# A change to a kernel

A Trainium2 kernel in Tile. Each change is traced through the code before it is run; then its result is given, and at the end why.

## The inputs

From the reference program:

~~~python
D_MODEL = 2048
BATCH = 1
SEQ = 512
DEPTH = 1
CHUNK = 64
EPS = 1e-6
MIN_FORGET = 1e-30
A_VAL = 128
A_KEY = 128
A_VW = D_MODEL // 2
A_HEADS = A_VW // A_VAL
A_KW = A_HEADS * A_KEY
B_WIDTH = D_MODEL // 2
B_WINDOWS = (2, 4, 8, 16)
B_GROUPS = len(B_WINDOWS)
B_GW = B_WIDTH // B_GROUPS
IN_SIZES = (A_KW, A_KW, A_VW, A_VW, B_WIDTH, B_WIDTH, D_MODEL, D_MODEL)
IN_COLS = sum(IN_SIZES)
IN_SPLITS = [int(v) for v in np.cumsum(IN_SIZES)[:-1]]
kernel_name = "hybrid_hgrn2_pool_gated_trunk"
_drawn_inputs = setup_inputs
def setup_inputs(seed: int = 0) -> dict:
    key = jax.random.key(seed)
    ks = jax.random.split(key, 16)
    nrm = jax.random.normal
    f32 = jnp.float32
    return {
        "x": nrm(ks[0], (BATCH, SEQ, D_MODEL), f32),
        "c": nrm(ks[1], (BATCH, D_MODEL), f32),
        "w_ada": nrm(ks[2], (DEPTH, D_MODEL, 3 * D_MODEL), f32) * (0.5 * D_MODEL ** -0.5),
        "b_ada": nrm(ks[3], (DEPTH, 3 * D_MODEL), f32) * 0.02,
        "norm_pre": 1.0 + 0.1 * nrm(ks[4], (DEPTH, D_MODEL), f32),
        "norm_post": 1.0 + 0.1 * nrm(ks[5], (DEPTH, D_MODEL), f32),
        "w_in": nrm(ks[6], (DEPTH, D_MODEL, IN_COLS), f32) * D_MODEL ** -0.5,
        "lower_bounds": nrm(ks[7], (DEPTH, A_KW), f32),
        "hgrn_norm": 1.0 + 0.1 * nrm(ks[8], (DEPTH, A_VW), f32),
        "pool_w": nrm(ks[9], (DEPTH, B_GROUPS, B_GW, B_GW), f32) * B_GW ** -0.5,
        "pool_scale": 1.0 + 0.1 * nrm(ks[10], (DEPTH, B_WIDTH), f32),
        "w_proj_a": nrm(ks[11], (DEPTH, A_VW, D_MODEL), f32) * A_VW ** -0.5,
        "w_proj_b": nrm(ks[12], (DEPTH, B_WIDTH, D_MODEL), f32) * B_WIDTH ** -0.5,
        "w_out": nrm(ks[13], (DEPTH, D_MODEL, D_MODEL), f32) * D_MODEL ** -0.5,
    }
def setup_inputs(seed=0):
    import zlib
    import numpy as np
    out = dict(_drawn_inputs(seed))
    spreads = {}
    factors = {}
    for name, (base, spread) in spreads.items():
        noise = np.random.default_rng([zlib.crc32(name.encode()), seed]).standard_normal(out[name].shape)
        drawn = base * np.exp(spread * noise) if base else spread * noise
        out[name] = __import__('jax').numpy.asarray(drawn.astype(out[name].dtype))
    for name, factor in factors.items():
        out[name] = (out[name] * factor).astype(out[name].dtype)
    return out
~~~

## The kernel

This version passes the check below. Lines that stand in the diff are not repeated here, as marked.

~~~python
# ... lines 1 to 4 stand in the diff
from concourse.masks import make_identity
from concourse._compat import with_exitstack
F32 = mybir.dt.float32
F32R = mybir.dt.float32r
I32 = mybir.dt.int32
AF = mybir.ActivationFunctionType
ALU = mybir.AluOpType
P = 128
D = 2048
S = 512
KT = D // P
TT = S // P
NH = 8
EPS = 1e-6
# ... lines 19 to 24 stand in the diff
@with_exitstack
def trunk(ctx, tc, x, c, w_ada, b_ada, norm_pre, norm_post, w_in, lower_bounds, hgrn_norm,
          pool_w, pool_scale, w_proj_a, w_proj_b, w_out, out):
    nc = tc.nc
    x, w_ada, w_in, out = x[0], w_ada[0], w_in[0], out[0]
    pool_w, w_proj_a, w_proj_b, w_out = pool_w[0], w_proj_a[0], w_proj_b[0], w_out[0]
    const = ctx.enter_context(tc.tile_pool(name="const", bufs=1))
    act = ctx.enter_context(tc.tile_pool(name="act", bufs=1))
    ring = ctx.enter_context(tc.tile_pool(name="ring", bufs=1))
    small = ctx.enter_context(tc.tile_pool(name="small", bufs=2))
    dram = ctx.enter_context(tc.tile_pool(name="dram", bufs=1, space=bass.MemoryType.DRAM))
    ps = ctx.enter_context(tc.tile_pool(name="ps", bufs=4, space=bass.MemoryType.PSUM))
    pg = ctx.enter_context(tc.tile_pool(name="pg", bufs=4, space=bass.MemoryType.PSUM))
    def t_h(name, dt=F32R):
        return act.tile([P, S], dt, tag="h", bufs=32, name=name)
    def t_s(name, dt=F32):
        return act.tile([P, S], dt, tag="s", bufs=32, name=name)
    def t_w(name, n=S, dt=F32):
        return act.tile([P, 528], dt, tag="w", bufs=10, name=name)[:, :n]
    def t_ps(name):
        return ps.tile([P, S], F32, tag="ps", name=name)
    def t_pg(name):
        return pg.tile([P, S], F32, tag="pg", name=name)
    last_load = [None]
    def load(dst, src):
        if last_load[0] is None:
            d = nc.sync.dma_start(dst, src)
        else:
            with tc.issue_after(last_load[0]):
# ... lines 54 to 61 stand in the diff
    nc.vector.memset(ones, 1.0)
    ones_v = const.tile([P, P], F32R, name="ones_v")
    nc.vector.tensor_scalar(ones_v, ones, 1.0 / P, None, op0=ALU.mult)
    eps_t = const.tile([P, 1], F32, name="eps_t")
    nc.vector.memset(eps_t, EPS)
    scan_mask = const.tile([P, S], F32, name="scan_mask")
    nc.vector.memset(scan_mask, 1.0)
    nc.vector.memset(scan_mask.rearrange("p (c t) -> p c t", t=CH)[:, :, 0:1], 0.0)
# ... lines 70 to 78 stand in the diff
                                pattern=[[-step, nb], [0, m]], channel_multiplier=1)
# ... lines 80 to 89 stand in the diff
        (R_C, R_NP, c), (R_NP, R_SH, norm_pre), (R_SH, R_LB, b_ada[:, 0:2 * D]),
        (R_LB, R_HN, lower_bounds), (R_HN, R_PS, hgrn_norm), (R_PS, NR, pool_scale),
    ):
        nc.scalar.dma_start(vec_in[r0:r1, :], src.rearrange("o (r p) -> (o r) p", p=P))
    def w_piece(name, src, k0, nk, c0, n, eng=None):
        raw = ring.tile([P, nk, n], F32, tag="raw", bufs=4, name=f"{name}_raw")
        load(raw, src[k0 * P:(k0 + nk) * P, c0:c0 + n].rearrange("(k p) n -> p k n", p=P))
# ... lines 97 to 103 stand in the diff
        last_hi[0] = ins_of(nc.scalar.copy(hi, src))
# ... lines 105 to 113 stand in the diff
    nc.vector.tensor_copy(vec, vp[:, :NR])
    c_act = const.tile([P, KT], F32, name="c_act")
    nc.scalar.activation(c_act, vec[:, R_C:R_NP], AF.Silu)
    lb_raw = vec[:, R_LB:R_HN]
    lb = const.tile([P, NH], F32, name="lb")
    oml = const.tile([P, NH], F32, name="oml")
    lb_e = const.tile([P, NH], F32, name="lb_e")
    lb_r = const.tile([P, NH], F32, name="lb_r")
    lb_m = const.tile([P, NH], F32, name="lb_m")
    nc.vector.tensor_copy(lb_m, lb_raw)
    nc.vector.tensor_sub(lb_e, lb_raw, lb_m)
    nc.scalar.activation(lb_e, lb_e, AF.Exp)
    nc.vector.reciprocal(lb_r, lb_e)
    nc.vector.tensor_mul(lb_e, lb_e, lb_r)
    nc.vector.tensor_sub(lb, lb_e, lb_e)
    nc.vector.tensor_scalar(oml, lb, -1.0, 1.0, op0=ALU.mult, op1=ALU.add)
    ada_acc = {}
    def ada_sum(k, k0, n, src):
        if k < 2:
            ada_acc[k0, k] = t_w(f"ada_acc_{k0}_{k}", n)
        acc = ada_acc[k0, k % 2]
        if k < 2:
            nc.vector.tensor_scalar(acc, src, c_act[:, k:k + 1], None, op0=ALU.mult)
        else:
            nc.vector.scalar_tensor_tensor(acc, src, c_act[:, k:k + 1], acc, op0=ALU.mult, op1=ALU.add)
        if k == KT - 1:
            nc.vector.tensor_add(acc, acc, ada_acc[k0, 0])
            ada_acc[k0] = acc
    def ada(k0, nk, rows=range(KT)):
        n = 2 * nk * P
        for k in rows:
            a = (t_h(f"ada_{k0}_{k}", F32) if k0 < 4 else t_s(f"ada_{k0}_{k}"))[:, :n]
            load(a.rearrange("p (s n) -> p s n", s=2),
                 w_ada[k * P:(k + 1) * P, 0:2 * D].rearrange("p (s n) -> p s n", s=2)[:, :, k0 * P:(k0 + nk) * P])
            ada_sum(k, k0, n, a)
    for kr in range(0, KT, 4):
        a0 = ring.tile([P, 4, 2, P], F32, tag="raw", bufs=4, name=f"ada_0_{kr}")
        for i in range(2):
            load(a0[:, :, i], w_ada[kr * P:(kr + 4) * P, i * D:i * D + P].rearrange("(r p) n -> p r n", p=P))
        for r in range(4):
            ada_sum(kr + r, 0, 2 * P, a0[:, r].rearrange("p s n -> p (s n)"))
    xq = [[t_s(f"x_{t}_{j}") for j in range(4)] for t in range(TT)]
    for t in range(TT):
        for j in range(4):
            load(xq[t][j], x[t * P:(t + 1) * P, j * S:(j + 1) * S])
    def rstd_of(ssum, n, tag, r):
        v = small.tile([P, 1], F32, tag=f"{tag}_v", name=f"{tag}_v")
        r0 = small.tile([P, 1], F32, tag=f"{tag}_r", name=f"{tag}_r")
        y = small.tile([P, 1], F32, tag=f"{tag}_y", name=f"{tag}_y")
        nc.vector.tensor_scalar(v, ssum, 1.0 / n, EPS, op0=ALU.mult, op1=ALU.add)
        nc.scalar.activation(r0, v, AF.Sqrt)
        nc.vector.reciprocal(r0, r0)
        nc.vector.scalar_tensor_tensor(y, r0, r0, v, op0=ALU.mult, op1=ALU.mult)
        nc.vector.tensor_scalar(y, y, -0.5, 1.5, op0=ALU.mult, op1=ALU.add)
        nc.vector.tensor_mul(r, r0, y)
    g_base = const.tile([P, KT], F32, name="g_base")
    nc.vector.scalar_tensor_tensor(g_base, vec[:, R_SC:R_LB], 1.0, vec[:, R_NP:R_SH], op0=ALU.add, op1=ALU.mult)
    warm = small.tile([P, 1], F32, tag="warm", name="warm")
    nc.scalar.activation(warm, lb_e[:, 0:1], AF.Sqrt)
    ssx = const.tile([P, TT, 4], F32, name="ssx")
    rx = const.tile([P, TT], F32, name="rx")
    diag = [const.tile([P, P], F32, name=f"diag_{t}") for t in range(TT)]
    with tc.high_priority():
        for t in range(TT):
            for j in range(4):
                junk = t_w(f"junk_{t}_{j}")
                nc.scalar.activation(junk, xq[t][j], AF.Square, accum_out=ssx[:, t, j:j + 1])
            s1 = small.tile([P, 1], F32, tag="s1", name=f"ssx_{t}")
            nc.vector.reduce_sum(s1, ssx[:, t], axis=mybir.AxisListType.X)
            rstd_of(s1, D, "rx", rx[:, t:t + 1])
            rx_done = nc.vector.tensor_scalar(diag[t], ident, rx[:, t:t + 1], None, op0=ALU.mult)
    hh, hl = [None] * KT, [None] * KT
    def make_h(k0, nk):
        acc = ada_acc[k0]
        mp = t_pg(f"mod_ps_{k0}")
        for i in range(2 * nk):
            nc.tensor.matmul(mp[:, i:i + 1], acc[:, i * P:(i + 1) * P], ones[:, 0:1], start=True, stop=True)
        sh = const.tile([P, nk], F32, name=f"sh_{k0}")
        g = const.tile([P, nk], F32, name=f"g_{k0}")
        for r in range(nk):
            k = k0 + r
            nc.scalar.activation(g[:, r:r + 1], mp[:, nk + r:nk + r + 1], AF.Identity,
                                 scale=vec[:, R_NP + k:R_NP + k + 1], bias=g_base[:, k:k + 1])
            nc.scalar.activation(sh[:, r:r + 1], mp[:, r:r + 1], AF.Identity, bias=vec[:, R_SH + k:R_SH + k + 1])
        for r in range(nk):
            k = k0 + r
            tp = t_pg(f"xT_{k}")
            for t in range(TT):
                o, xs = tp[:, t * P:(t + 1) * P], xq[t][k // 4][:, (k % 4) * P:(k % 4 + 1) * P]
                if k < 4:
                    nc.tensor.matmul(o, xs, diag[t], start=True, stop=True)
                else:
                    nc.tensor.transpose(o, xs, ident)
            hf = t_w(f"hf_{k}")
            nc.scalar.activation(hf, tp, AF.Identity, scale=g[:, r:r + 1], bias=sh[:, r:r + 1])
            hh[k], hl[k] = split(f"h_{k}", hf, t_h, nc.gpsimd)
    def cols(name, src, k0, nk, c0, xh, xl, outs, k_first, k_last, eng=None):
        cols_mm(w_piece(name, src, k0, nk, c0, P * len(outs), eng), k0, nk, xh, xl, outs, k_first, k_last)
    def cols_mm(w, k0, nk, xh, xl, outs, k_first, k_last):
        wh, wl = w
        for m, o in enumerate(outs):
            for r in range(nk):
                k = k0 + r
                mm3(o, wh[:, r, m * P:(m + 1) * P], wl[:, r, m * P:(m + 1) * P],
                    xh[k], xl[k], k == k_first, k == k_last)
    def proj2(name, src, nk, c0, xh, xl, outs):
        for k0 in range(0, nk, 4):
            cols(f"{name}_{k0}", src, k0, 4, c0, xh, xl, outs, 0, nk - 1)
    def in2(name, c0):
        outs = [t_ps(f"{name}_ps0"), t_ps(f"{name}_ps1")]
        proj2(name, w_in, KT, c0, hh, hl, outs)
        return outs
    a_raw, q_t, v_t = [None] * NH, [None] * NH, [[None] * TT for _ in range(2)]
    def evac_f(h, p):
        a_raw[h] = t_s(f"a_{h}")
        nc.scalar.copy(a_raw[h], p)
    def evac_q(h, p):
        q_t[h] = t_s(f"q_{h}")
        nc.scalar.activation(q_t[h], p, AF.Silu)
    def v_half(i):
        outs = [t_ps(f"v_{i}_ps{t}") for t in range(TT)]
        for k0 in range(0, KT, 2):
            wh, wl = w_piece(f"v_{i}_{k0}", w_in, k0, 2, OFF_V + i * S, S)
            for r in range(2):
# ... lines 238 to 246 stand in the diff
                nc.scalar.copy(v_t[i][t], outs[t])
            else:
                nc.vector.tensor_copy(v_t[i][t], outs[t])
    y_dram = [dram.tile([NH, P, S], F32, name="ya_dram"), dram.tile([NH, P, S], F32, name="yb_dram")]
    sz_a = [None] * NH
    o_sb = [None] * NH
    def hgrn(h):
        lb_h, oml_h = lb[:, h:h + 1], oml[:, h:h + 1]
        sg = t_w(f"sg_{h}")
        nc.scalar.activation(sg, a_raw[h], AF.Sigmoid)
        kk = t_w(f"k_{h}")
        nc.scalar.activation(kk, a_raw[h], AF.Sigmoid, scale=-1.0)
        nc.vector.tensor_scalar(kk, kk, oml_h, None, op0=ALU.mult)
        nc.vector.tensor_scalar(sg, sg, oml_h, lb_h, op0=ALU.mult, op1=ALU.add)
        nc.vector.tensor_scalar(sg, sg, MIN_FORGET, None, op0=ALU.max)
        l1 = t_w(f"l1_{h}")
        nc.vector.tensor_scalar(l1, sg, 1.0 / LN_SPLIT, None, op0=ALU.min)
        nc.vector.tensor_scalar(sg, sg, 1.0 / LN_SPLIT, None, op0=ALU.max)
        nc.scalar.activation(l1, l1, AF.Ln, scale=LN_SPLIT)
        nc.scalar.activation(sg, sg, AF.Ln)
        nc.vector.tensor_add(l1, l1, sg)
        v2 = lambda t: t.rearrange("p (b two) -> p b two", two=2)
        kp, qp = t_w(f"kp_{h}"), t_w(f"qp_{h}")
        nc.scalar.activation(v2(kp)[:, :, 0], v2(l1)[:, :, 1], AF.Exp, scale=0.5)
        nc.scalar.activation(v2(kp)[:, :, 1], v2(l1)[:, :, 1], AF.Exp, scale=-0.5)
        q = q_t[h]
        nc.vector.tensor_mul(v2(qp)[:, :, 0], v2(q)[:, :, 0], v2(kp)[:, :, 1])
        nc.vector.tensor_mul(v2(qp)[:, :, 1], v2(q)[:, :, 1], v2(kp)[:, :, 0])
        nc.vector.tensor_mul(kp, kk, kp)
        L = sg
# ... lines 277 to 323 stand in the diff
        nc.vector.tensor_sub(R.rearrange("p (c t) -> p c t", t=CH), Lc[:, :, CH - 1:CH].to_broadcast([P, 8, CH]), Lc)
        nc.scalar.activation(R, R, AF.Exp)
        G = small.tile([P, 2, 8], F32, tag="G", name=f"G_{h}")
        nc.gpsimd.memset(G, 0.0)
        T4 = T.rearrange("p (a b) -> p a b", b=4)
        G4 = G[:, 0].rearrange("p (a b) -> p a b", b=4)
        nc.gpsimd.tensor_copy(G4[:, :, 0], T4[:, :, 1])
        nc.gpsimd.tensor_copy(G4[:, :, 3], T4[:, :, 2])
        nc.gpsimd.tensor_copy(G[:, 1, 2:3], T[:, 3:4])
        nc.gpsimd.tensor_add(G[:, 1, 1:2], G[:, 1, 2:3], T[:, 2:3])
        nc.gpsimd.tensor_add(G[:, 1, 0:1], G[:, 1, 1:2], T[:, 1:2])
        nc.gpsimd.tensor_copy(G[:, 1, 5:6], T[:, 4:5])
# ... lines 336 to 390 stand in the diff
        sz_a[h] = sz
    def finish_a(h):
        y = o_sb[h]
        nc.vector.scalar_tensor_tensor(y, y, vec[:, R_HN + h:R_HN + h + 1], sz_a[h], op0=ALU.mult, op1=ALU.mult)
        nc.gpsimd.dma_start(y_dram[0][h], y)
    pooled = [None] * NH
    def pool_tile(i, p):
        w = WINDOWS[i // 2]
        v = t_w(f"vb_{i}", 528)
        nc.vector.memset(v[:, 0:16], 0.0)
        nc.scalar.copy(v[:, 16:528], p)
        cur, n, lo = v, 1, 0
        while n < w:
            nxt = t_w(f"vb_{i}_{n}", 528)
            lo += n
            nc.vector.tensor_add(nxt[:, lo:528], cur[:, lo:528], cur[:, lo - n:528 - n])
            cur, n = nxt, 2 * n
        if w > 1:
            nc.vector.scalar_tensor_tensor(cur[:, 16:16 + w - 1], cur[:, 16:16 + w - 1], float(w),
                                           inv_pos[:, 0:w - 1], op0=ALU.mult, op1=ALU.mult)
        pl = t_w(f"pl_{i}")
        nc.vector.scalar_tensor_tensor(pl, cur[:, 16:528], 1.0 / w, v[:, 16:528], op0=ALU.mult, op1=ALU.subtract)
        pooled[i] = split(f"pl_{i}", pl, t_s)
    def pool_group(gi, zp):
        hi, lo = w_piece(f"pw_{gi}", pool_w[gi], 0, 2, 0, 256)
        for m in range(2):
            i = 2 * gi + m
            sz = t_w(f"szb_{i}")
            nc.scalar.activation(sz, zp[m], AF.Silu)
            mx = t_pg(f"mix_{i}")
            for k in range(2):
                ph, pl = pooled[2 * gi + k]
                mm3(mx, hi[:, k, m * P:(m + 1) * P], lo[:, k, m * P:(m + 1) * P], ph, pl, k == 0, k == 1)
            y = t_w(f"yb_{i}")
            nc.vector.scalar_tensor_tensor(y, mx, vec[:, R_PS + i:R_PS + i + 1], sz, op0=ALU.mult, op1=ALU.mult)
            nc.gpsimd.dma_start(y_dram[1][i], y)
    gate = [None] * 4
    def gate_rows(j, k):
        if k == 0:
            gate[j] = t_w(f"gate_{j}")
        t = t_w(f"gw_{j}_{k}")
        load(t, w_ada[k * P:(k + 1) * P, 2 * D + j * S:2 * D + (j + 1) * S])
        if k == 0:
            nc.vector.tensor_scalar(gate[j], t, c_act[:, 0:1], None, op0=ALU.mult)
        else:
            nc.vector.scalar_tensor_tensor(gate[j], t, c_act[:, k:k + 1], gate[j], op0=ALU.mult, op1=ALU.add)
    def gate_finish(j):
        acc = gate[j]
        br = t_w(f"bg_{j}")
        load(br[0:1, :], b_ada[:, 2 * D + j * S:2 * D + (j + 1) * S])
        nc.vector.tensor_add(acc[0:1, :], acc[0:1, :], br[0:1, :])
# ... lines 442 to 448 stand in the diff
    gp = nc.gpsimd
    def banks(name):
        return [t_ps(f"{name}_{i}") for i in range(4)], [t_pg(f"{name}_{i}") for i in range(4, 6)]
    saved = {"A": [None] * 6, "B": [None] * 6}
    def w_part(name, k0, k1):
        return [w_piece(f"{name}_{k0}_{i}", w_in, k0, k1 + 1 - k0, c0, n * P, gp)
                for i, (c0, n) in enumerate({"A": A, "B": B}[name])]
    def mm_part(name, w, banks_, k0, k1, k_first, k_last):
        for i in range(2):
            cols_mm(w[i], k0, k1 + 1 - k0, hh, hl, banks_[i], k_first, k_last)
    def spill(name, banks_):
        for i, p in enumerate(banks_[0] + banks_[1]):
            if saved[name][i] is None:
                saved[name][i] = t_s(f"saved_{name}_{i}")
                nc.scalar.copy(saved[name][i], p)
            else:
                nc.vector.tensor_add(saved[name][i], p, saved[name][i])
    def x_scale(j):
        for t in range(TT):
            nc.scalar.activation(xq[t][j], xq[t][j], AF.Copy, scale=rx[:, t:t + 1])
    runs = [("A", (0, 0), (1, 2)), ("B", (0, 0), (1, 2), (3, 4)), ("A", (3, 4), (5, 6)), ("B", (5, 6), (7, 8)),
            ("A", (7, 8), (9, 10)), ("B", (9, 10), (11, 12)), ("A", (11, 12), (13, 14), (15, 15)), ("B", (13, 14), (15, 15))]
    chunks = [(r[0], k0, k1, r[1][0], r[-1][1]) for r in runs for k0, k1 in r[1:]]
    H0, H1 = range(KT // 2), range(KT // 2, KT)
    ada_at = {0: [(1, range(KT))], 1: [(3, H0)], 2: [(3, H1)], 3: [(5, H0)], 4: [(5, H1)], 5: [(7, H0)], 6: [(7, H1)],
              7: [(9, H0)], 8: [(9, H1)], 9: [(11, H0)], 10: [(11, H1)], 11: [(13, H0)], 12: [(13, H1)], 13: [(15, range(KT))]}
    h_at = {0: 0, 1: 1, 3: 3, 5: 5, 7: 7, 9: 9, 11: 11, 13: 13, 14: 15}
    scale_at = {2: 1, 5: 2, 9: 3}
    w_next = w_part("A", 0, 0)
    for n, (name, k0, k1, k_first, k_last) in enumerate(chunks):
        w, w_ins = w_next, last_w[0]
        for k, rows in ada_at.get(n, ()):
            with tc.issue_after(ins_of(rx_done)):
                ada(k, 1 if k == 15 else 2, rows)
        if n + 1 < len(chunks):
            w_next = w_part(*chunks[n + 1][:3])
        if n in h_at:
            with tc.issue_after(w_ins) if n > 1 else nullcontext():
                make_h(h_at[n], 1 if h_at[n] in (0, 15) else 2)
        if n in scale_at:
            with tc.issue_after(last_hi[0]):
                x_scale(scale_at[n])
        if k0 == k_first:
            p = banks(f"g0_{n}")
        mm_part(name, w, p, k0, k1, k_first, k_last)
        if k1 == k_last:
            spill(name, p)
    for i in range(4):
        a_raw[i], a_raw[4 + i] = saved["A"][i], saved["B"][i]
    for i in range(2):
# ... lines 499 to 525 stand in the diff
                gate_rows(i // KT, i % KT)
            if (m + 2) % 8 == 0:
                gate_finish((b * KT + m) // 8)
            for r in range(2):
                sig[b][m + r] = t_s(f"sig{b}_{m + r}")
                nc.scalar.activation(sig[b][m + r], o2[r], AF.Sigmoid)
    yh, yl = [[None] * NH, [None] * NH], [[None] * NH, [None] * NH]
    for b in range(2):
        for k in range(NH):
            y = t_w(f"y{b}_{k}")
            nc.gpsimd.dma_start(y, y_dram[b][k])
            yh[b][k], yl[b][k] = split(f"y{b}_{k}", y, t_h)
    mh, ml = [None] * KT, [None] * KT
    for m in range(0, KT, 2):
        pa = [t_ps(f"pa_{m}"), t_ps(f"pa_{m + 1}")]
        proj2(f"pa{m}", w_proj_a, NH, m * P, yh[0], yl[0], pa)
        pb = [t_pg(f"pb_{m}"), t_pg(f"pb_{m + 1}")]
        proj2(f"pb{m}", w_proj_b, NH, m * P, yh[1], yl[1], pb)
        for r in range(2):
            sa, sb = sig[0][m + r], sig[1][m + r]
            nc.vector.tensor_mul(sa, pa[r], sa)
            nc.vector.tensor_mul(sb, pb[r], sb)
            mg = t_w(f"mg_{m + r}")
            nc.vector.tensor_add(mg, sa, sb)
            mh[m + r], ml[m + r] = split(f"m_{m + r}", mg, t_s)
    og = [[None] * 4 for _ in range(TT)]
    xr = [[None] * 4 for _ in range(TT)]
    ss = [const.tile([P, 4], F32, name=f"ss_{t}") for t in range(TT)]
    def out_cols(j, split_k, done):
        alloc = t_ps if j % 2 == 0 else t_pg
# ... lines 556 to 564 stand in the diff
            for t in range(TT):
                for r in range(2):
                    mm(t, k + r, r, w)
        rest = [(k, piece(k)) for k in range(split_k, KT, 2)]
        for t in range(TT):
            for k, w in rest:
                for r in range(2):
                    mm(t, k + r, r, w)
            junk = t_w(f"ojunk_{j}_{t}")
            nc.scalar.activation(junk, outs[t], AF.Square, accum_out=ss[t][:, j:j + 1])
            og[t][j] = t_h(f"og_{t}_{j}", F32)
            nc.vector.tensor_mul(og[t][j], outs[t], gate[j])
            done(t)
    def finish(t):
        s1 = small.tile([P, 1], F32, tag="s1", name=f"s1_{t}")
        nc.vector.reduce_sum(s1, ss[t], axis=mybir.AxisListType.X)
        ro = small.tile([P, 1], F32, tag="ro", name=f"ro_{t}")
        rstd_of(s1, D, "ro", ro)
        for j in range(4):
            if j == 0:
                nc.gpsimd.tensor_scalar(og[t][j], og[t][j], ro, 1.0, op0=ALU.mult, op1=ALU.mult)
                nc.gpsimd.tensor_add(og[t][j], og[t][j], xr[t][j])
            else:
                nc.vector.scalar_tensor_tensor(og[t][j], og[t][j], ro, xr[t][j], op0=ALU.mult, op1=ALU.add)
            nc.sync.dma_start(out[t * P:(t + 1) * P, j * S:(j + 1) * S], og[t][j])
    for j in range(3):
        out_cols(j, KT, lambda t: None)
    for t in range(TT):
        for j in range(4):
            xr[t][j] = t_h(f"xr_{t}_{j}", F32)
            nc.gpsimd.dma_start(xr[t][j], x[t * P:(t + 1) * P, j * S:(j + 1) * S])
    out_cols(3, KT // 2, finish)
_INS = ["x", "c", "w_ada", "b_ada", "norm_pre", "norm_post", "w_in", "lower_bounds", "hgrn_norm",
        "pool_w", "pool_scale", "w_proj_a", "w_proj_b", "w_out"]
_OUTS = [((1, 512, 2048), "float32")]
def kernel(**inputs):
    import numpy as _np
    import concourse.bacc as _bacc
    import concourse.tile as _tile
    from concourse import mybir as _mybir
    from concourse.bass_utils import run_bass_kernel_spmd as _run
    nc = _bacc.Bacc("TRN2", target_bir_lowering=False, num_devices=1)
    arrays, args = {}, []
    for name in _INS:
        a = _np.ascontiguousarray(inputs[name])
        arrays[f"in_{name}_dram"] = a
        args.append(nc.dram_tensor(f"in_{name}_dram", a.shape, _mybir.dt.from_np(a.dtype), kind="ExternalInput").ap())
    for i, (shape, dtype) in enumerate(_OUTS):
        dt = _mybir.dt.from_np(_np.dtype(dtype))
        args.append(nc.dram_tensor(f"out_{i}_dram", shape, dt, kind="ExternalOutput").ap())
    with _tile.TileContext(nc) as tc:
        trunk(tc, *args)
    r = _run(nc, [arrays], core_ids=[0])
    got = tuple(r.results[0][f"out_{i}_dram"] for i in range(len(_OUTS)))
    return got[0]
~~~

## The check

Each version is built for the chip and then run in the instruction-level simulator with its race detector on. The run must end, and the outputs must be finite and agree with the reference within bounds. A version can fail by a data race, a semaphore race, a deadlock, NaN or inf, wrong values, a read of memory that it has not written, or a refusal by the build. The simulator fills memory that was never written with NaN and refuses most reads of bytes that still belong to an earlier tile. Tile gives a tile its slot at its first write; tiles of one tag take their slots in the order in which the code first writes them, while other ready work may be reordered; a deadlock over slots is found when the kernel is built.

## Change 1, to the kernel above

~~~diff
--- before.py
+++ after.py
@@ -1,4 +1,5 @@
 from contextlib import ExitStack, nullcontext
+from itertools import cycle
 import concourse.bass as bass
 import concourse.tile as tile
 from concourse import mybir
@@ -19,6 +20,8 @@
 MIN_FORGET = 1e-30
 CH = 64
 LN_SPLIT = 2.0**50
+ZA_AT = 8
+D0, D1, D2, D3, D4, D5, D6 = 12, 10, 10, 10, 6, 5, 6
 WINDOWS = (2, 4, 8, 16)
 OFF_Q, OFF_F, OFF_V, OFF_ZA = 0, 1024, 2048, 3072
 OFF_VB, OFF_ZB, OFF_GA, OFF_GB = 4096, 5120, 6144, 8192
@@ -54,8 +57,33 @@
                 d = nc.sync.dma_start(dst, src)
         last_load[0] = ins_of(d)
     last_hi, last_w = [None], [None]
+    turn = cycle((0, 1))
     def ins_of(d):
         return getattr(d, "ins", d)
+    in_order, last_mm = [False], [None]
+    def matmul(o, lhsT, rhs, start, stop):
+        if in_order[0] and last_mm[0] is not None:
+            with tc.issue_after(last_mm[0]):
+                d = nc.tensor.matmul(o, lhsT, rhs, start=start, stop=stop)
+        else:
+            d = nc.tensor.matmul(o, lhsT, rhs, start=start, stop=stop)
+        last_mm[0] = ins_of(d)
+    def transpose(o, src):
+        with tc.issue_after(last_mm[0]):
+            last_mm[0] = ins_of(nc.tensor.transpose(o, src, ident))
+    steps, wait, heads_done = [], [0], []
+    def tick(n=1):
+        wait[0] -= n
+        while steps and wait[0] <= 0:
+            try:
+                wait[0] += next(steps[0])
+            except StopIteration:
+                steps.pop(0)
+        if not steps:
+            wait[0] = 0
+    def finish_heads(n):
+        while steps and len(heads_done) < n:
+            tick(1)
     ident = const.tile([P, P], F32, name="ident")
     make_identity(nc, ident)
     ones = const.tile([P, P], F32, name="ones")
@@ -70,9 +98,8 @@
     inv_pos = const.tile([P, 16], F32, name="inv_pos")
     for i in range(16):
         nc.gpsimd.memset(inv_pos[:, i:i + 1], 1.0 / (i + 1))
-    def band_mask(name, step, lo, hi, m):
-        nb = CH // m
-        t = const.tile([P, CH], F32, name=name)
+    def band_mask(name, step, lo, hi, m, nb):
+        t = const.tile([P, nb * m], F32, name=name)
         nc.gpsimd.memset(t, 1.0)
         v = t.rearrange("p (b r) -> p b r", r=m)
         nc.gpsimd.affine_select(out=v, in_=v, compare_op=ALU.is_ge, fill=0.0, base=-lo,
@@ -80,10 +107,11 @@
         nc.gpsimd.affine_select(out=v, in_=v, compare_op=ALU.is_ge, fill=0.0, base=hi,
                                 pattern=[[step, nb], [0, m]], channel_multiplier=-1)
         return t
-    masks = {m: band_mask(f"mask_{m}", 2 * m, 0, m - 1, m) for m in (2, 4, 8, 16)}
+    masks = {m: [band_mask(f"mask_{m}_{i}", 4 * m, i * m, i * m + m - 1, (3 - i) * m, P // (4 * m)) for i in range(3)]
+             for m in (2, 8)}
     mask_pair = const.tile([P, P], F32, name="mask_pair")
     for i in range(2):
-        nc.gpsimd.tensor_copy(mask_pair.rearrange("p (b two) -> p b two", two=2)[:, :, i], band_mask(f"mask_pair_{i}", 2, 0, i, 1))
+        nc.gpsimd.tensor_copy(mask_pair.rearrange("p (b two) -> p b two", two=2)[:, :, i], band_mask(f"mask_pair_{i}", 2, 0, i, 1, CH))
     vec_in = const.tile([96, P], F32, name="vec_in")
     R_C, R_NP, R_SH, R_SC, R_LB, R_HN, R_PS, NR = 0, 16, 32, 48, 64, 72, 80, 88
     for r0, r1, src in (
@@ -97,7 +125,7 @@
         hi = ring.tile([P, nk, n], F32R, tag="whi", bufs=4, name=f"{name}_hi")
         lo = ring.tile([P, nk, n], F32R, tag="wlo", bufs=4, name=f"{name}_lo")
         last_w[0] = ins_of(nc.scalar.copy(hi, raw))
-        (eng or nc.vector).tensor_sub(lo, raw, hi.bitcast(F32))
+        (eng or (nc.gpsimd if steps and next(turn) else nc.vector)).tensor_sub(lo, raw, hi.bitcast(F32))
         return hi, lo
     def split(name, src, alloc, eng=None):
         hi, lo = alloc(f"{name}_hi", F32R), alloc(f"{name}_lo", F32R)
@@ -105,9 +133,11 @@
         (eng or nc.vector).tensor_sub(lo, src, hi.bitcast(F32))
         return hi, lo
     def mm3(o, wh, wl, xh, xl, first, last):
-        nc.tensor.matmul(o, wh, xh, start=first, stop=False)
-        nc.tensor.matmul(o, wh, xl, start=False, stop=False)
-        nc.tensor.matmul(o, wl, xh, start=False, stop=last)
+        matmul(o, wh, xh, first, False)
+        matmul(o, wh, xl, False, False)
+        matmul(o, wl, xh, False, last)
+        if in_order[0]:
+            tick()
     vp = t_pg("vec_ps")
     nc.tensor.transpose(vp[:, :NR], vec_in[:NR, :], ident[:NR, :NR])
     vec = const.tile([P, NR], F32, name="vec")
@@ -238,9 +268,10 @@
                 k = k0 + r
                 for t in range(TT):
                     sl = slice(t * P, (t + 1) * P)
-                    nc.tensor.matmul(outs[t], hh[k][:, sl], wh[:, r], start=k == 0, stop=False)
-                    nc.tensor.matmul(outs[t], hh[k][:, sl], wl[:, r], start=False, stop=False)
-                    nc.tensor.matmul(outs[t], hl[k][:, sl], wh[:, r], start=False, stop=k == KT - 1)
+                    matmul(outs[t], hh[k][:, sl], wh[:, r], k == 0, False)
+                    matmul(outs[t], hh[k][:, sl], wl[:, r], False, False)
+                    matmul(outs[t], hl[k][:, sl], wh[:, r], False, k == KT - 1)
+                    tick()
         for t in range(TT):
             v_t[i][t] = t_s(f"v_{i}_{t}")
             if t % 2:
@@ -277,47 +308,63 @@
         nc.vector.tensor_tensor_scan(L, scan_mask, l1, 0.0, op0=ALU.mult, op1=ALU.add)
         sd = t_w(f"sd_{h}")
         nc.gpsimd.memset(sd, 0.0)
-        def level_mm(o, ktile, qsel):
-            for cc in range(TT):
-                nc.tensor.matmul(o[:, cc], ktile[:, cc * P:(cc + 1) * P], qsel(cc), start=True, stop=True)
+        sc = sd.rearrange("p (c t) -> p c t", c=TT)
+        def quarter_operands(m):
+            nb = P // (4 * m)
+            E = t_w(f"E_{h}_{m}")
+            Er, Lr = (t.rearrange("p (b r) -> p b r", r=m) for t in (E, L))
+            nc.vector.tensor_sub(Er, Lr[:, :, m - 1:m].to_broadcast([P, S // m, m]), Lr)
+            nc.scalar.activation(E, E, AF.Exp)
+            nc.vector.tensor_mul(E, kk, E)
+            qs = []
+            for half in range(2):
+                qt = t_w(f"qs_{h}_{m}_{half}", 384)
+                sl = slice(half * 256, half * 256 + 256)
+                Lv, qv = (t[:, sl].rearrange("p (c b n) -> p c b n", c=2, n=4 * m) for t in (L, q))
+                dst = [qt.rearrange("p (c t) -> p c t", c=2)[:, :, c0:c0 + w * 32].rearrange("p c (b n) -> p c b n", n=w * m)
+                       for c0, w in ((0, 3), (96, 2), (160, 1))]
+                for i in range(3):
+                    nc.vector.tensor_sub(dst[i], Lv[:, :, :, (i + 1) * m:],
+                                         Lv[:, :, :, (i + 1) * m - 1:(i + 1) * m].to_broadcast([P, 2, nb, (3 - i) * m]))
+                nc.scalar.activation(qt, qt, AF.Exp)
+                for i in range(3):
+                    nc.vector.tensor_mul(dst[i], qv[:, :, :, (i + 1) * m:], dst[i])
+                qs.append(qt)
+            return E, qs
+        def quarter_scores(m, E, qs):
+            nb = P // (4 * m)
+            for half in range(2):
+                o = t_pg(f"lv_{h}_{m}_{half}")[:, :384].rearrange("p (c t) -> p c t", c=2)
+                for c in range(2):
+                    cc = 2 * half + c
+                    matmul(o[:, c], E[:, cc * P:(cc + 1) * P], qs[half][:, c * 192:(c + 1) * 192], True, True)
+                sv = sc[:, 2 * half:2 * half + 2].rearrange("p c (b n) -> p c b n", n=4 * m)
+                for i, (c0, w) in enumerate(((0, 3), (96, 2), (160, 1))):
+                    nc.vector.copy_predicated(
+                        sv[:, :, :, (i + 1) * m:],
+                        masks[m][i].rearrange("p (b n) -> p b n", n=w * m).bitcast(I32).unsqueeze(1).to_broadcast([P, 2, nb, w * m]),
+                        o[:, :, c0:c0 + w * 32].rearrange("p c (b n) -> p c b n", n=w * m))
+        E2 = quarter_operands(2)
+        yield D0
         po = t_pg(f"po_{h}")
-        level_mm(po.rearrange("p (c t) -> p c t", c=TT), kp, lambda cc: qp[:, cc * P:(cc + 1) * P])
-        nc.vector.copy_predicated(sd.rearrange("p (c t) -> p c t", c=TT),
-                                  mask_pair.bitcast(I32).unsqueeze(1).to_broadcast([P, TT, P]),
+        for cc in range(TT):
+            sl = slice(cc * P, (cc + 1) * P)
+            matmul(po[:, sl], kp[:, sl], qp[:, sl], True, True)
+        nc.vector.copy_predicated(sc, mask_pair.bitcast(I32).unsqueeze(1).to_broadcast([P, TT, P]),
                                   po.rearrange("p (c t) -> p c t", c=TT))
-        pair = None
-        for li, m in enumerate((2, 4, 8, 16, 32)):
-            nb = S // (2 * m)
-            Lv = L.rearrange("p (b two r) -> p b two r", two=2, r=m)
-            ref = Lv[:, :, 0, m - 1:m].to_broadcast([P, nb, m])
-            E = t_w(f"E_{h}_{m}")
-            Ev = E.rearrange("p (b two r) -> p b two r", two=2, r=m)
-            nc.vector.tensor_sub(Ev[:, :, 0, :], ref, Lv[:, :, 0, :])
-            nc.vector.tensor_sub(Ev[:, :, 1, :], Lv[:, :, 1, :], ref)
-            nc.scalar.activation(E, E, AF.Exp)
-            qs = t_w(f"qs_{h}_{m}")
-            qv = q.rearrange("p (b two r) -> p b two r", two=2, r=m)
-            nc.vector.tensor_mul(qs[:, :S // 2].rearrange("p (b r) -> p b r", r=m), qv[:, :, 1, :], Ev[:, :, 1, :])
-            if li % 2 == 0:
-                pair = t_pg(f"lv_{h}_{m}").rearrange("p (e c t) -> p e c t", e=2, c=TT)
-            o = pair[:, li % 2]
-            if m < 32:
-                nc.vector.tensor_mul(E, kk, E)
-                level_mm(o, E, lambda cc: qs[:, cc * CH:(cc + 1) * CH])
-                nc.vector.copy_predicated(
-                    sd.rearrange("p (c b two r) -> p c b two r", c=TT, two=2, r=m)[:, :, :, 1, :],
-                    masks[m].rearrange("p (b r) -> p b r", r=m).bitcast(I32).unsqueeze(1).to_broadcast([P, TT, CH // m, m]),
-                    o.rearrange("p c (b r) -> p c b r", r=m))
-            else:
-                ks = t_w(f"ks_{h}", S // 2)
-                nc.vector.tensor_mul(ks.rearrange("p (b r) -> p b r", r=m),
-                                     kk.rearrange("p (b two r) -> p b two r", two=2, r=m)[:, :, 0, :], Ev[:, :, 0, :])
-                for cc in range(TT):
-                    sl = slice(cc * CH, (cc + 1) * CH)
-                    nc.tensor.matmul(o[:CH, cc], ks[:, sl], qs[:, sl], start=True, stop=True)
-                sv = sd.rearrange("p (c b two r) -> p c b two r", c=TT, two=2, r=m)
-                for b in range(2):
-                    nc.vector.tensor_copy(sv[b * CH:b * CH + m, :, b, 1, :], o[b * m:(b + 1) * m, :, b * m:(b + 1) * m])
+        E8 = quarter_operands(8)
+        yield D1
+        quarter_scores(2, *E2)
+        m = 32
+        Lv, qv, kv = (t.rearrange("p (b two r) -> p b two r", two=2, r=m) for t in (L, q, kk))
+        ref = Lv[:, :, 0, m - 1:m].to_broadcast([P, 8, m])
+        E = t_w(f"E_{h}_{m}")
+        Ev = E.rearrange("p (two b r) -> p two b r", two=2, r=m)
+        nc.vector.tensor_sub(Ev[:, 0], ref, Lv[:, :, 0, :])
+        nc.vector.tensor_sub(Ev[:, 1], Lv[:, :, 1, :], ref)
+        nc.scalar.activation(E, E, AF.Exp)
+        nc.vector.tensor_mul(Ev[:, 0], kv[:, :, 0, :], Ev[:, 0])
+        nc.vector.tensor_mul(Ev[:, 1], qv[:, :, 1, :], Ev[:, 1])
         Lc = L.rearrange("p (c t) -> p c t", t=CH)
         T = Lc[:, :, CH - 1]
         R = t_w(f"R_{h}")
@@ -336,55 +383,70 @@
         nc.gpsimd.tensor_add(G[:, 1, 6:7], G[:, 1, 5:6], T[:, 5:6])
         nc.gpsimd.tensor_add(G[:, 1, 7:8], G[:, 1, 6:7], T[:, 6:7])
         nc.scalar.activation(G, G, AF.Exp)
-        A = L
+        A = t_w(f"A_{h}")
         nc.scalar.activation(A, L, AF.Exp)
         nc.vector.tensor_mul(A, q, A)
         nc.vector.tensor_mul(R, kk, R)
-        o = pair[:, 1]
-        for cc in range(TT):
-            nc.tensor.matmul(o[:CH, cc], R[:, cc * P:cc * P + CH], A[:, cc * P + CH:(cc + 1) * P], start=True, stop=True)
-        nc.vector.tensor_copy(sd.rearrange("p (c t) -> p c t", c=TT)[:CH, :, CH:], o[:CH])
-        X = t_w(f"X_{h}")
+        yield D2
+        quarter_scores(8, *E8)
         def scaled(dst, src, c0, g):
             nc.vector.tensor_mul(dst.rearrange("p (c t) -> p c t", t=CH),
                                  src[:, c0 * CH:c0 * CH + dst.shape[1]].rearrange("p (c t) -> p c t", t=CH),
                                  G[:, g, c0:c0 + dst.shape[1] // CH].unsqueeze(2).to_broadcast([P, dst.shape[1] // CH, CH]))
+        X, Y = t_w(f"X_{h}"), t_w(f"Y_{h}")
+        scaled(Y[:, 0:256], R, 0, 1)
+        scaled(Y[:, 256:512], A, 4, 1)
         scaled(X[:, 0:128], R, 0, 0)
         scaled(X[:, 128:256], A, 2, 0)
         scaled(X[:, 256:384], R, 4, 0)
         scaled(X[:, 384:512], A, 6, 0)
-        Y = t_w(f"Y_{h}")
-        scaled(Y[:, 0:256], R, 0, 1)
-        scaled(Y[:, 256:512], A, 4, 1)
-        so = [t_w(f"so0_{h}", 384), t_w(f"so1_{h}", 384)]
-        far = [t_pg(f"far0_{h}"), t_pg(f"far1_{h}")]
-        nc.tensor.matmul(far[0][:, 0:128], X[:, 0:128], X[:, 128:256], start=True, stop=True)
-        nc.tensor.matmul(far[0][:, 128:384], Y[:, 0:128], Y[:, 256:512], start=True, stop=True)
-        nc.tensor.matmul(far[1][:, 0:256], Y[:, 128:256], Y[:, 256:512], start=True, stop=True)
-        nc.tensor.matmul(far[1][:, 256:384], X[:, 256:384], X[:, 384:512], start=True, stop=True)
-        nc.scalar.copy(so[0], far[0][:, :384])
-        nc.vector.tensor_copy(so[1], far[1][:, :384])
+        yield D3
+        pair = t_pg(f"lv_{h}_32").rearrange("p (e c t) -> p e c t", e=2, c=TT)
+        for cc in range(TT):
+            sl = slice(cc * CH, (cc + 1) * CH)
+            matmul(pair[:CH, 0, cc], E[:, sl], E[:, 256 + cc * CH:256 + (cc + 1) * CH], True, True)
+            matmul(pair[:CH, 1, cc], R[:, cc * P:cc * P + CH], A[:, cc * P + CH:(cc + 1) * P], True, True)
+        sv = sd.rearrange("p (c b two r) -> p c b two r", c=TT, two=2, r=m)
+        for b in range(2):
+            nc.vector.tensor_copy(sv[b * CH:b * CH + m, :, b, 1, :], pair[b * m:(b + 1) * m, 0, :, b * m:(b + 1) * m])
+        nc.vector.tensor_copy(sc[:CH, :, CH:], pair[:CH, 1])
+        far = t_pg(f"far_{h}")
+        matmul(far[:, 0:128], X[:, 0:128], X[:, 128:256], True, True)
+        matmul(far[:, 128:256], X[:, 256:384], X[:, 384:512], True, True)
+        for i in range(2):
+            transpose(far[:, 256 + i * P:256 + (i + 1) * P], Y[:, i * P:(i + 1) * P])
+        so = t_w(f"so_{h}")
+        nc.scalar.copy(so, far)
+        yield D4
+        V = [v_t[h // 4][t][:, (h % 4) * P:(h % 4 + 1) * P] for t in range(TT)]
+        sp = t_pg(f"state_{h}")[:, :P]
+        for i in range(2):
+            matmul(sp, so[:, 256 + i * P:256 + (i + 1) * P], V[i], i == 0, i == 1)
+        st = t_w(f"state_{h}_sb", P)
+        nc.scalar.copy(st, sp)
+        yield D5
         op = t_pg(f"o_{h}")
-        V = [v_t[h // 4][t][:, (h % 4) * P:(h % 4 + 1) * P] for t in range(TT)]
-        nc.tensor.matmul(op[:, 0:128], V[0], sd[:, 0:128], start=True, stop=False)
-        nc.tensor.matmul(op[:, 128:512], V[0], so[0], start=False, stop=False)
-        nc.tensor.matmul(op[:, 128:256], V[1], sd[:, 128:256], start=False, stop=False)
-        nc.tensor.matmul(op[:, 256:512], V[1], so[1][:, 0:256], start=False, stop=False)
-        nc.tensor.matmul(op[:, 256:384], V[2], sd[:, 256:384], start=False, stop=False)
-        nc.tensor.matmul(op[:, 384:512], V[2], so[1][:, 256:384], start=False, stop=False)
-        nc.tensor.matmul(op[:, 384:512], V[3], sd[:, 384:512], start=False, stop=True)
+        matmul(op[:, 0:128], V[0], sd[:, 0:128], True, False)
+        matmul(op[:, 128:256], V[0], so[:, 0:128], False, False)
+        matmul(op[:, 128:256], V[1], sd[:, 128:256], False, False)
+        matmul(op[:, 256:384], V[2], sd[:, 256:384], False, False)
+        matmul(op[:, 384:512], V[2], so[:, 128:256], False, False)
+        matmul(op[:, 384:512], V[3], sd[:, 384:512], False, False)
+        matmul(op[:, 256:512], st, Y[:, 256:512], False, True)
         o = t_s(f"o_{h}")
         nc.scalar.copy(o, op)
         sq = t_w(f"sq_{h}")
         nc.scalar.activation(sq, op, AF.Square)
         sqh, sql = split(f"sq_{h}", sq, lambda name, dt: t_w(name, S, dt))
+        yield D6
         ms = t_pg(f"ms_{h}")
-        nc.tensor.matmul(ms, ones_v, sqh, start=True, stop=False)
-        nc.tensor.matmul(ms, ones_v, sql, start=False, stop=True)
+        matmul(ms, ones_v, sqh, True, False)
+        matmul(ms, ones_v, sql, False, True)
         nc.scalar.activation(sq, ms, AF.Sqrt, bias=eps_t)
         nc.vector.reciprocal(sq, sq)
         nc.vector.tensor_mul(o, o, sq)
         o_sb[h] = o
+        heads_done.append(h)
     def gate_a(h, p):
         sz = t_w(f"sza_{h}")
         nc.scalar.activation(sz, p, AF.Silu)
@@ -442,7 +504,7 @@
         np_b = t_w(f"npost_{j}")
         load(np_b, norm_post[:, j * S:(j + 1) * S].to_broadcast([P, S]))
         gp = t_pg(f"gate_ps_{j}")
-        nc.tensor.matmul(gp, ones, acc, start=True, stop=True)
+        matmul(gp, ones, acc, True, True)
         nc.vector.tensor_mul(acc, gp, np_b)
     A = [(OFF_F, 4), (OFF_Q, 2)]
     B = [(OFF_F + S, 4), (OFF_Q + 256, 2)]
@@ -499,27 +561,29 @@
         for n, q in ((i, saved["A"][4 + i]), (2 + i, saved["B"][4 + i])):
             q_t[n] = q
             nc.scalar.activation(q, q, AF.Silu)
+    in_order[0] = True
     v_half(0)
-    hgrn(0)
-    for n, h in enumerate((4, 6)):
+    steps += [hgrn(h) for h in range(4)]
+    for h in (4, 6):
         o2 = in2(f"q{h}", OFF_Q + h * P)
         evac_q(h, o2[0]); evac_q(h + 1, o2[1])
-        hgrn(1 + n)
     v_half(1)
-    hgrn(3)
+    steps += [hgrn(h) for h in range(4, NH)]
     for gi in range(4):
         o2 = in2(f"vb{gi}", OFF_VB + gi * 256)
         pool_tile(2 * gi, o2[0]); pool_tile(2 * gi + 1, o2[1])
         o2 = in2(f"zb{gi}", OFF_ZB + gi * 256)
         pool_group(gi, o2)
-        hgrn(4 + gi)
-    for h in range(0, NH, 2):
-        o2 = in2(f"za{h}", OFF_ZA + h * P)
-        gate_a(h, o2[0]); gate_a(h + 1, o2[1])
-        finish_a(h); finish_a(h + 1)
     sig = [[None] * KT, [None] * KT]
     for b, off in ((0, OFF_GA), (1, OFF_GB)):
         for m in range(0, KT, 2):
+            if (b, m) == (0, ZA_AT):
+                for h in range(0, NH, 2):
+                    o2 = in2(f"za{h}", OFF_ZA + h * P)
+                    finish_heads(h + 2)
+                    for i in range(2):
+                        gate_a(h + i, o2[i])
+                        finish_a(h + i)
             o2 = in2(f"g{b}_{m}", off + m * P)
             for n in range(4):
                 i = (b * KT + m) * 2 + n
@@ -556,9 +620,9 @@
         outs = [alloc(f"out_{j}_{t}") for t in range(TT)]
         def mm(t, k, r, w):
             sl = slice(t * P, (t + 1) * P)
-            nc.tensor.matmul(outs[t], mh[k][:, sl], w[0][:, r], start=k == 0, stop=False)
-            nc.tensor.matmul(outs[t], mh[k][:, sl], w[1][:, r], start=False, stop=False)
-            nc.tensor.matmul(outs[t], ml[k][:, sl], w[0][:, r], start=False, stop=k == KT - 1)
+            matmul(outs[t], mh[k][:, sl], w[0][:, r], k == 0, False)
+            matmul(outs[t], mh[k][:, sl], w[1][:, r], False, False)
+            matmul(outs[t], ml[k][:, sl], w[0][:, r], False, k == KT - 1)
         piece = lambda k: w_piece(f"wo_{j}_{k}", w_out, k, 2, j * S, S)
         for k in range(0, split_k, 2):
             w = piece(k)
~~~

### Trace

1. Hunks in order.
 - Import of `cycle`; constants `ZA_AT`, `D0`..`D6`.
 - Helpers: `matmul` and `transpose` chained by `tc.issue_after(last_mm[0])`; `tick` drives the generators in `steps`.
 - Masks: `band_mask` gains `nb`; `masks` holds three strips each for m = 2 and 8.
 - `w_piece`: the `lo` subtraction alternates between GpSimd and VectorE while `steps` is non-empty.
 - `mm3` and `v_half`: chained matmuls and one `tick()` per group.
 - `hgrn`: becomes a generator with seven yields and new tag-"w" tiles (`E`, two `qs` per level, `A`, `so`, `state`); PSUM tag "pg" per step.
 - `gate_finish` and `out_cols`: use `matmul`.
 - Driver: heads queued in `steps`; the za block moves to `(b, m) == (0, 8)` behind `finish_heads`.

2. Masks. For m = 2, strip i has `nb` = 16 and width (3-i)*2, so its tile has 96, 64 or 32 columns. `dst` and `sv` have widths 192 in total and 4m-(i+1)m per block; these agree. The predicates use 4-byte I32 views, as `mask_pair` does. For a query in strip i of block b, the kept keys are partitions 4mb+im to 4mb+im+m-1, matching `-lo` and `base=hi`. The shapes close.

3. Output algebra. `op` starts with `matmul(op[:, 0:128], V[0], ..., True, False)`. By the Trainium skill's PSUM page, `first_mm` clears the bits of the whole bank, so columns 128:512 overwrite at their first matmul and add after. Columns 256:512 collect V[2], V[3] and `st`; `st` is the sum of Y-transposed against V[0] and V[1], which covers keys 0..255 for queries 256..511. `far` holds four closed products in one bank, none accumulating. No wrong value appears here.

4. Slots of tag "w": `bufs=10`. Live tiles of a head at each yield:
 - D0: `sg` (as L), `kk`, `kp`, `qp`, `sd`, `E_2`, and two `qs_2` make 8. `l1` is last read by the scan.
 - D1: the `po` matmuls release `kp` and `qp`; `E_8` and two `qs_8` are added. L, `kk`, `sd`, `E_2`, two `qs_2`, `E_8`, two `qs_8` make 9. L and `kk` are still read by the m = 32 step, `R` and `A`; `E_2` and `qs_2` only by `quarter_scores(2, ...)` after the yield.
 - D2: `sd`, `E_8`, two `qs_8`, `E_32`, `R`, `A` make 7. Later steps hold fewer.
 Other code also draws from this tag, so the question is which of it lands in the D0 or D1 window.

5. Tick count. One head takes 12+10+10+10+6+5+6 = 59. The first tick gives wait -1+12 = 11, so the second step falls at tick 12; head h starts at tick 59h. A StopIteration starts the next head in the same loop.
 - `in2`: 4 pieces of 4 rows by 2 outputs = 32 ticks. `q4` and `q6` end at 64.
 - `v_half(1)`: 8*2*4 = 64, ending at 128. Heads 2 and 3 are still queued, so nothing resets.
 - Each `gi`: 32+32+4 = 68. Four of them end at 400.
 - `g0_0`: ticks 401 to 432. Head 7 starts at 413; its second step is at 425, its third at 435.

6. `pool_tile` first. For gi = 2 it runs after tick 296, with head 5 (started at 295) in D0: 8 live. `v` is the 9th, `vb_4_1` the 10th, `vb_4_2` an 11th. Does that lock? The next release is `kp`/`qp` at tick 307, inside `in2("zb2")`. The `raw` loads of zb2 do not follow any load into tag "w", and its `t_ps` outputs take the other two of four banks, since vb2 holds two. PE can therefore reach the `po` matmuls, and `vb_4_2` gets a slot. gi = 3 has head 6 at offset 10, again D0, and escapes through tick 366. Slow, but it ends.

7. Now the g loop. After tick 432 the code calls `gate_rows(0, 0)`. Head 7 is between 425 and 435, in D1 with 9 live tiles. `load(t, w_ada[...])` writes `gw_0_0`, which takes the 10th slot. Then `nc.vector.tensor_scalar(gate[j], t, ...)` first writes `gate_0`, an 11th tile. `gw_0_0` cannot be released before that instruction, because it is its input.

8. Can one of the other nine be released meanwhile? The next reader that frees any is `quarter_scores(2, *E2)` at tick 435, the third `mm3` of `in2("g0_2")`. Its matmuls go through `matmul`, whose `issue_after(last_mm[0])` places them behind those three `mm3` groups. Those groups need `w_piece("g0_2_0", ...)`, whose `raw` comes through `load`. `load` wraps each DMA in `tc.issue_after(last_load[0])`, and the loads before it in code are `gw_0_1`, `gw_0_2`, `gw_0_3`. `gw_0_1` is a tag-"w" tile first written after `gate_0`, so it has no slot either.

9. The cycle: `gate_0` waits for a slot; a slot waits for the `E_2`/`qs_2` scores matmuls; these wait in PE order for the g0_2 matmuls; these wait for the `raw` load; that load waits in the SP chain for `gw_0_1`; `gw_0_1` waits behind `gate_0` for a slot. Could reordering rescue it? Both edges are explicit, and first writes within a tag follow code order. The weights of g0_2 are not prefetched: `cols` calls `w_piece` inside `in2`, after `gate_rows`. Nothing between `i = (b * KT + m) * 2 + n` and `gate_rows` is hidden; the hunk ends at old line 525 and the listing resumes at 526.

10. Remaining places. `finish_heads` at m = 8 would find `steps` empty, since tick 472 falls inside m = 4, so `o_sb` and `sz_a` would be set before `finish_a`. `transpose` is first called after many matmuls, so `last_mm[0]` is set. GpSimd's `lo` subtraction touches SBUF only. These raise no fault.

11. Weighing: arithmetic and masks hold. The slot cycle at `gate_0` follows from counts on every schedule, because 9 + `gw_0_0` + `gate_0` exceeds 10 and both chains are enforced. It should be met while the kernel is being built, before any value is computed. The forecast is a deadlock over slots.

Verdict before the run: it deadlocks (chance of passing: 6 in 100).

### Result

The version deadlocked.

~~~text
DeadlockException: Deadlock detected!
Tile gate_0_5272 (needed by I-5275, InstTensorScalarPtr from kernel.py::496) is waiting for a slot of tag 'w' of pool 'act' (bufs=10); all of that tag's slots are held by E_7_2_5157, E_7_8_5231, gw_0_0_5273, k_7_5136, qs_7_2_0_5161, qs_7_2_1_5169, qs_7_8_0_5235, qs_7_8_1_5243, sd_7_5155, sg_7_5134.
If the tiles on a line above must be live at the same time, raise bufs= for their tag or give some of them another tag.
  line 679, in kernel: with _tile.TileContext(nc) as tc:
~~~

## Trying a fix

Steps 7 to 9 already found this: `gate_0` is refused by tag 'w', whose 10 slots hold `gw_0_0` and head 7's nine D1 tiles, `sg_7` to `qs_7_8_1`. The repair must issue `quarter_scores(2, *E2)` before `gate_rows(0, 0)`; one step of the head suffices.

~~~diff
--- before.py
+++ after.py
@@ -586,4 +586,6 @@
                         finish_a(h + i)
             o2 = in2(f"g{b}_{m}", off + m * P)
+            if (b, m) == (0, 0):
+                tick(wait[0])
             for n in range(4):
                 i = (b * KT + m) * 2 + n
~~~

Ticking by the remaining 3 runs exactly one more step, so the scores follow g0_0's matmuls, whose loads precede `gw_0_0`. `E_7_2` and both `qs_7_2` tiles go free; after `R` and `A`, seven tiles remain, and `gate_0` with one `gw` makes nine. Later steps hold fewer. Everything before this point keeps its order. The remaining risk is a later slot wait or a wrong value that no run has yet reached. Chance of passing: 82 in 100.

The patched version passed the check.

The run confirms that taking head 7 one step further before `gate_rows(0, 0)` is enough: the build gets past `gate_0`, and the outputs agree with the reference. It does not test the other D values or tick counts; the patched version was not run on a chip. The patch cures the fault for the check and gives up only the three `mm3` groups of `g0_2` between two of head 7's steps. The word "must" above is too strict: issuing the scores earlier is one repair, while the message names two others, a larger `bufs=` for tag 'w' or another tag for some of the tiles, and neither of these was run.

## Why change 1 failed

A slot of a tag comes free only after the last use of its tile. When all of the tag's slots are held and the issue order puts the next such use that would free any of them behind a load which itself queues behind the tile waiting for a slot, no order of the remaining work can help. The tag's full list is in the message; the rest of the cycle is read from the code.

Before the change `hgrn` ran through in one call, and every head was finished before the g loop, so no gate row met a head that still held its level operands.

On a chip. The build stops while the instructions are being ordered, so no program exists and nothing reaches a chip.

The trace in hindsight. The forecast before the run, a deadlock over slots, was right. Steps 4, 5, 7, 8 and 9 decided it, and they hold when recounted against the code.

Step 6 left out one place: at tick 192 head 3 is also in D1 with nine tiles, and `szb_0` and `yb_0` come to eleven. No load into tag "w" precedes the `vb1` weights there, so the PE chain goes on; the build got past it.

The patched version passes with one step of head 7 issued earlier, which bears out that the withheld release was what the cycle turned on.

To carry over. When work is cut into steps interleaved by a counter, count the ticks to each point where other code first writes a tile of the same tag, and add the live tiles there. If the sum exceeds `bufs`, follow the issue-order chains of matmuls and loads to see whether the release can still be reached.
